# A change to a kernel

A Trainium2 kernel in raw Bass. Each change is traced through the code before it is run; then its result is given, and at the end why.

## The inputs

From the reference program:

~~~python
D_MODEL = 1024
BATCH = 1
SEQ = 1024
DEPTH = 1
N_META = 16
HG_HEADS = 8
HG_DK = 128
HG_DV = D_MODEL // HG_HEADS
HG_KWIDTH = HG_HEADS * HG_DK
HG_VWIDTH = HG_HEADS * HG_DV
CHUNK = 64
SUB = 16
POOL_WINDOWS = (2, 4, 8, 16)
POOL_GROUPS = len(POOL_WINDOWS)
POOL_WIDTH = D_MODEL
POOL_GDIM = POOL_WIDTH // POOL_GROUPS
EPS = 1e-6
IN_SIZES = (HG_KWIDTH, HG_KWIDTH, HG_VWIDTH, HG_VWIDTH, POOL_WIDTH, POOL_WIDTH, D_MODEL, D_MODEL)
IN_COLS = sum(IN_SIZES)
kernel_name = 'hybrid_hgrn2_pool_block'
_drawn_inputs = setup_inputs
def setup_inputs(seed: int = 0) -> dict:
    key = jax.random.key(seed)
    ks = jax.random.split(key, 13)
    nrm = jax.random.normal
    d = D_MODEL
    f32 = jnp.float32
    return {
        'x': nrm(ks[0], (BATCH, SEQ, d), f32),
        'meta_tokens': nrm(ks[1], (N_META, d), f32),
        'norm_w': 1.0 + 0.02 * nrm(ks[2], (DEPTH, d), f32),
        'w_in': nrm(ks[3], (DEPTH, d, IN_COLS), f32) * d ** -0.5,
        'b_in': 0.01 * nrm(ks[4], (DEPTH, IN_COLS), f32),
        'lb_logits': 0.1 * nrm(ks[5], (DEPTH + 1, HG_KWIDTH), f32),
        'hg_norm_w': 1.0 + 0.02 * nrm(ks[6], (DEPTH, HG_VWIDTH), f32),
        'pool_w': nrm(ks[7], (DEPTH, POOL_GROUPS, POOL_GDIM, POOL_GDIM), f32) * POOL_GDIM ** -0.5,
        'pool_scale': 1.0 + 0.02 * nrm(ks[8], (DEPTH, POOL_WIDTH), f32),
        'w_down_hg': nrm(ks[9], (DEPTH, HG_VWIDTH, d), f32) * HG_VWIDTH ** -0.5,
        'w_down_pool': nrm(ks[10], (DEPTH, POOL_WIDTH, d), f32) * POOL_WIDTH ** -0.5,
        'w_out': nrm(ks[11], (DEPTH, d, d), f32) * d ** -0.5,
        'final_norm_w': 1.0 + 0.02 * nrm(ks[12], (d,), f32),
    }
def setup_inputs(seed=0):
    import zlib
    import numpy as np
    out = dict(_drawn_inputs(seed))
    spreads = {}
    factors = {'meta_tokens': 4.583,
     'norm_w': 3.662,
     'b_in': 6.119,
     'hg_norm_w': 8.0,
     'pool_scale': 8.0,
     'final_norm_w': 2.89}
    for name, (base, spread) in spreads.items():
        noise = np.random.default_rng([zlib.crc32(name.encode()), seed]).standard_normal(out[name].shape)
        drawn = base * np.exp(spread * noise) if base else spread * noise
        out[name] = jnp.asarray(drawn.astype(out[name].dtype))
    for name, factor in factors.items():
        out[name] = (out[name] * factor).astype(out[name].dtype)
    return out
~~~

## The kernel

This version passes the check below. Parts that the changes do not touch are left out, as marked.

~~~python
from contextlib import ExitStack
import concourse.bass as bass
from concourse import mybir
ALU = mybir.AluOpType
ACT = mybir.ActivationFunctionType
AX = mybir.AxisListType
F32 = mybir.dt.float32
F32R = mybir.dt.float32r
U8 = mybir.dt.uint8
P = 128
D = 1024
NK = D // P
SEQ = 1024
META = 16
# ... lines 15 to 19 left out
HALF = 512
KH = NK // 2
# ... lines 22 to 24 left out
PRODUCTS = 7
S1, S2, S3, S4 = range(4)
SUM_OF = {2: S2, 3: S1, 4: S3, 5: S4}
R_B11, R_B21, R_V6, R_V5, R_V7, R_B22, R_V4 = range(7)
# ... lines 29 to 44 left out
PAIRS = pair_table()
N_PAIRS = len(PAIRS)
P_POOL, P_MM, P_MH, P_DH, P_DP = 18, 26, 28, 32, 36
LAST = N_PAIRS - 1
# ... lines 49 to 61 left out
SPILLED = [(p, x) for p in range(N_PAIRS) for x in range(4) if PAIRS[p][1 + QUARTERS[x][0]][0] in (MP, MH)]
SPILL_AT = {key: n + 1 for n, key in enumerate(k for k in SPILLED if k[1] < 3)}
STORES_OF = {key: sum(1 for k in SPILLED[:n + 1] if k[1] == key[1]) for n, key in enumerate(SPILLED)}
# ... lines 65 to 77 left out
    for kind, first, second in PAIRS:
# ... lines 79 to 85 left out
class Steps:
    def __init__(self, eng, sem):
        self.eng, self.sem, self.n = eng, sem, 0
    def mark(self, instruction):
        instruction.then_inc(self.sem, 1)
        self.n += 1
    def settle(self):
        self.eng.wait_ge(self.sem, self.n)
def hybrid_block(nc, x, meta, norm_w, wstream, pool_w, b_in, lb_logits, hg_norm_w, pool_scale, final_norm_w, out):
    names = ExitStack()
    with names:
# ... lines 97 to 114 left out
        S = {n: names.enter_context(nc.semaphore(n)) for n in sem_names}
        tokens = x
        here = [16512]
        def at(name, shape, dtype, offset=None):
            size = 4 if dtype != U8 else 1
            for n in shape[1:]:
                size *= n
            if offset is None:
                offset = here[0]
                here[0] += (size + 31) // 32 * 32
            assert offset + size <= 229368, (name, offset + size)
            return nc.alloc_sbuf_tensor_at(name, shape, dtype, offset=offset)
# ... lines 127 to 137 left out
        R_AT = here[0]
        r_hi = [at(f"r_hi{n}", [P, KH, HALF], F32R, R_AT + n * 16384) for n in range(7)]
        r_lo = [at(f"r_lo{n}", [P, KH, HALF], F32R, R_AT + n * 16384 + 8192) for n in range(7)]
        b11_whole = at("b11_whole", [P, KH, HALF], F32, R_AT + R_V4 * 16384)
# ... lines 142 to 154 left out
        work = here[0]
# ... lines 156 to 180 left out
        xin = at("xin", [P, 3, D], F32, scratch)
        nw = at("nw", [P, D], F32, scratch + 12288)
        hrow = at("hrow", [P, 2, D], F32, scratch + 16384)
# ... lines 184 to 191 left out
        x_rs = at("x_rs", [P, 16], F32)
# ... lines 193 to 198 left out
        p_hi = at("p_hi", [P, 2, SEQ], F32R)
        p_lo = at("p_lo", [P, 2, SEQ], F32R)
# ... lines 201 to 203 left out
        pg = at("pg", [P, 2, SEQ], F32)
        pgs = [at(f"pgs{n}", [P, HALF], F32) for n in range(2)]
        b11, b12, b21, b22, v5 = (at(f"stage{n}", [P, KH, HALF], F32, work + 8192 * n) for n in range(5))
        STAGED = {R_B11: b11, R_B21: b21, R_V6: b11, R_V5: v5, R_V7: b12, R_B22: b22, R_V4: b21}
        side = work + 5 * 8192
# ... lines 209 to 220 stand in the diff
        zz = at("zz", [P, CHUNKS, HALF], F32, ring_at)
        xr = at("xr", [P, 2, HALF], F32, snaps_at)
        zsq = at("zsq", [P, HALF], F32, snaps_at + 4096)
        row = at("row", [P, 2, D], F32, work)
        z1 = at("z1", [P, 2, HALF], F32, work + 8192)
        fnw = at("fnw", [P, D], F32, work + 12288)
        z_ss = at("z_ss", [P, 2, CHUNKS], F32, work + 53248)
        z_ms = at("z_ms", [P, CHUNKS], F32, work + 53248 + 64)
        z_rs = at("z_rs", [P, CHUNKS], F32, work + 53248 + 96)
# ... lines 230 to 237 left out
        a_dram = nc.dram_tensor("a_spill", [NK, 2, P, HALF], F32, kind="Internal").ap()
        c_dram = nc.dram_tensor("c_spill", [NK, 2, P, HALF], F32, kind="Internal").ap()
# ... lines 240 to 245 left out
        spill_stored = tuple(S[f"spill_stored{n}"] for n in range(4))
        c_stored = tuple(S[f"c_stored{n}"] for n in range(4))
        g_loaded = (S["g_loaded0"], S["g_loaded1"])
        part_stored = tuple(S[f"part_stored{n}"] for n in range(4))
# ... lines 250 to 256 left out
        def quarter(p, n, t):
            kind = PAIRS[p][0]
# ... lines 259 to 301 left out
        def pool_area_free(eng):
            for n in (0, 2):
                eng.wait_ge(spill_stored[n], 16 * STORES_OF[17, n])
            for n in (1, 3):
                eng.wait_ge(spill_stored[n], 16 * STORES_OF[16, n])
            for t in range(2):
                eng.wait_ge(a_stored[t], 16 * HEADS)
        def uu_free(eng):
            eng.wait_ge(S["o_mm"], HEADS)
            for n in range(4):
                eng.wait_ge(spill_stored[n], 16 * STORES_OF[16, n])
# ... lines 313 to 317 left out
        def _(sp):
            def load_raw(b):
                if b >= RAWS:
                    p, n = divmod(b - RAWS, 2)
                    if p < N_PAIRS:
                        sp.wait_ge(S["sums_made"], 4 * p + 4)
                        sp.wait_ge(S["w_lo"], POS[p, 6 if n else 1] + 1)
                    else:
                        sp.wait_ge(S["wo_lo"], b - RAWS - 2 * N_PAIRS + 1)
                sp.dma_start(raw[b % RAWS][:, :], wstream[b]).then_inc(raw_loaded[b % RAWS], 16)
            def load_x(i):
                if i >= 3:
                    sp.wait_ge(S["h_row"], i - 2)
                sp.dma_start(xin[:, i % 3, :], tokens[(i - 1) * P:i * P, :]).then_inc(x_loaded[i % 3], 16)
            sp.dma_start(xin[0:META, 0, :], meta[:, :]).then_inc(x_loaded[0], 16)
# ... lines 333 to 343 left out
            def load_gate(u):
                n, t = QUARTERS[u % 4]
                after(sp, S["part_made"], u - 1)
                sp.wait_ge(spill_stored[u % 4], 16 * STORES_OF[P_MH + u // 4, u % 4])
                sp.dma_start(gate_in[u % 2][:, :], gate_dram[MH][2 * (u // 4) + n, t]).then_inc(g_loaded[u % 2], 16)
# ... lines 349 to 357 stand in the diff
                sp.dma_start(pt_in[u % 3][:, :], part_dram[blk, t]).then_inc(sp_loaded[u % 3], 16)
            for b in range(3, 2 * N_PAIRS + 8):
                load_raw(b)
                p, n = divmod(b - 2, 2)
                if n == 1 and P_DH <= p < N_PAIRS:
                    for u in range(4):
                        if p < P_DP:
                            load_gate(4 * (p - P_DH) + u)
                        else:
                            load_merge(4 * (p - P_DP) + u)
            for n, t in enumerate(T_ORDER):
                sp.wait_ge(S["row_left_done"], n + 1)
                sp.wait_ge(S["row_right_done"], n + 1)
                sp.dma_start(out[t * P:(t + 1) * P, :], row[:, n % 2, :]).then_inc(row_stored[n % 2], 16)
            for s in range(2):
                sp.wait_ge(row_stored[s], 16 * (CHUNKS // 2))
        @block.gpsimd
        def _(pool):
# ... lines 376 to 380 left out
            for n in range(2):
                steps.mark(pool.affine_select(out=stack[:, :], in_=stack[:, :], compare_op=ALU.not_equal, fill=1.0,
                                              base=-n * META, pattern=[[-1, META]], channel_multiplier=1))
                steps.settle()
# ... lines 385 to 388 left out
            for dst, src in params:
                pool.dma_start(dst, src).then_inc(S["params_loaded"], 16)
            for i in range(CHUNKS + 1):
                rows = META if i == 0 else P
# ... lines 393 to 406 stand in the diff
                                              pattern=pattern, channel_multiplier=channel))
            level0 = mask1[:, 0:2, :].rearrange("p a (b j) -> p (a b) j", j=2)
            odd = mask1[:, 3, :]
            halves = [(m, mask1[:, n, :].rearrange("p (b j) -> p b j", j=1 << m), lo, hi)
                      for m, n, lo, hi in ((1, 2, 0, 1), (2, 4, 0, 3), (3, 5, 4, 7), (3, 6, 0, 3), (4, 7, 0, 15))]
            steps.settle()
# ... lines 413 to 416 left out
            steps.settle()
# ... lines 418 to 431 left out
            def store_spill(p, x):
# ... lines 433 to 439 left out
                pool.dma_start(gate_dram[mat][blk, t], quarter(p, n, t)).then_inc(spill_stored[x], 16)
# ... lines 441 to 452 left out
            for g in range(4):
                after(pool, S["pw_lo"], g)
                pool.dma_start(pw[:, :], pool_w[g]).then_inc(S["pw_loaded"], 16)
                for k in range(4):
                    pool.wait_ge(S["c_made"], 4 * g + k + 1)
# ... lines 458 to 489 stand in the diff
                x = u % 4
                n, t = QUARTERS[x]
# ... lines 492 to 503 stand in the diff
                pool.dma_start(xr[:, v % 2, :], tokens[t * P:(t + 1) * P, n * HALF:(n + 1) * HALF]) \
                    .then_inc(xr_loaded[v % 2], 16)
            def z_rstd(n):
# ... lines 507 to 509 left out
            pool.wait_ge(S["added"], ADDED[LAST, 12])
# ... lines 511 to 521 left out
        def _(act):
            steps = Steps(act, S["act_step"])
            act.dma_start(nw[:, :], norm_w[0:1, :].to_broadcast([P, D])).then_inc(S["norm_row_loaded"], 16)
            act.dma_start(logits[:, :, :], lb_logits[:, :, :]).then_inc(S["logits_loaded"], 16)
            def high(o):
# ... lines 527 to 533 left out
                act.activation(w_hi[o % RING][:, :], operand(o), ACT.Copy).then_inc(S["w_hi"], 1)
# ... lines 535 to 540 left out
            def banks_of(i, rows):
                return [b[:, :].rearrange("p (k t) -> p k t", k=KH)[:, :, 0:rows] for b in h_banks[i % 2]]
            def meta_tile():
                act.wait_ge(S["h_tr"], 1)
                lower, upper = banks_of(0, META)
                act.activation(hmf[:, 0], lower, ACT.Copy)
                act.activation(hmf[:, 1], upper, ACT.Copy).then_inc(S["hm_copied"], 1)
            def meta_high():
                act.wait_ge(S["hm_made"], 1)
                act.activation(hm[:, :, :, 0:META], hmf[:, :, :, :], ACT.Copy).then_inc(S["hm_hi"], 1)
            def first_tile(i):
# ... lines 552 to 560 stand in the diff
                lower, upper = banks_of(i, P)
                c = slice((i - 5) * P, (i - 4) * P)
                act.activation(r_lo_f[R_B22][:, :, c], lower, ACT.Copy).then_inc(S["h_copied"], 1)
                act.activation(r_hi[R_B22][:, :, c], upper, ACT.Copy).then_inc(S["h_hi"], 1)
            def v_high(i):
                c = slice((i - 5) * P, (i - 4) * P)
                for n, v in enumerate((R_V5, R_V7, R_V6, R_V4)):
                    act.wait_ge(S["v_made"], 4 * (i - 5) + n + 1)
                    act.activation(r_hi[v][:, :, c], r_lo_f[v][:, :, c], ACT.Copy).then_inc(S["v_hi"], 1)
# ... lines 570 to 588 left out
            def last_quarter(p):
                kind, g = PAIRS[p][0], (p - P_POOL) // 2
                act.wait_ge(S["mm_done"], POS[p, 6] + 1)
                src, dst, b = bank_of(p, 6)[:, :], quarter(p, 1, 0), bias_of(p, 1)
# ... lines 593 to 595 left out
                elif kind in ("QG", "MG"):
                    r = p // 2 - 1
                    act.wait_ge(S["h_row"], CHUNKS + 1)
# ... lines 599 to 613 left out
                elif kind in ("QM", "MM", "MH"):
                    if p == 1:
                        act.wait_ge(S["h_tr"], CHUNKS + 1)
# ... lines 617 to 622 left out
                    else:
                        act.wait_ge(spill_stored[3], 16 * STORES_OF[p - 1, 3])
                    ins = act.activation(dst, src, ACT.Sigmoid, bias=b, scale=-1.0)
                elif kind == "DH":
                    if p == P_DH:
                        act.wait_ge(spill_stored[3], 16 * STORES_OF[p - 1, 3])
                    else:
                        act.wait_ge(part_stored[3], 16 * (p - P_DH))
                    ins = leave(dst, src, b, -1.0)
                else:
                    act.wait_ge(S["r_lo"], 10 if p == P_DP else 14)
# ... lines 634 to 650 left out
            def meta_copy(p, n):
# ... lines 652 to 654 left out
                act.activation(mt[:, :], acc[3 - n][0:2 * META, 0:P], ACT.Copy).then_inc(S["mt_copied"], 1)
# ... lines 656 to 669 left out
            def during(p, i):
                if i == 0:
                    if p - 1 in META_AT:
                        meta_copy(p - 1, 1)
                    extra(p - 1, 2)
                    last_quarter(p - 1)
                elif i == 1:
                    copy_first(p)
                elif i == 2:
                    if p in META_AT:
                        meta_copy(p, 0)
                elif i == 3:
                    copy_second(p)
                    if p - 1 in META_AT:
                        meta_place(p - 1, 1)
                    extra(p, 0)
                elif i == 4:
                    copy_fifth(p)
                elif i == 5 and p in META_AT:
                    meta_place(p, 0)
                elif i == 6:
                    extra(p, 1)
                if POS[p, i] + 3 < N_PROD:
                    high(POS[p, i] + 3)
# ... lines 694 to 775 left out
            act.activation(mask[:, :, :], mask1[:, :, :], ACT.Copy).then_inc(S["masks_spread"], 1)
# ... lines 777 to 809 left out
            def pooled_high(g, k):
# ... lines 811 to 813 left out
                act.activation(p_hi[:, k, :], tmp, ACT.Copy).then_inc(S["p_hi"], 1)
            def pool_weights_high(g):
                act.wait_ge(S["pw_loaded"], 16 * g + 16)
                after(act, S["mix_mm"], 4 * g)
                act.activation(pw_hi[:, :], pw[:, :], ACT.Copy).then_inc(S["pw_hi"], 1)
            def load_stage(f):
                src = (a_dram, c_dram)[f]
                for dst, half, t in ((b11, 0, 0), (b12, 0, 1), (b22, 1, 1), (b21, 1, 0)):
                    act.dma_start(dst[:, :, :], src[4 * half:4 * half + 4, t].rearrange("k p t -> p k t")) \
                        .then_inc(S["stage_loaded"], 16)
            for p in range(P_POOL, P_MH):
                for i in range(PRODUCTS):
# ... lines 826 to 832 left out
                    elif i == 3 and p == P_MM + 1:
                        side_area_free(act)
                        for x in range(4):
                            act.wait_ge(spill_stored[x], 16 * STORES_OF[P_MM, x])
                        load_stage(0)
            def operand_high(f, i):
                act.wait_ge(S["mm_done"], POS[(P_DH, P_DP)[f] - 1, i] + 1)
                if i in (R_V6, R_V5, R_V7, R_V4):
                    act.wait_ge(S["stage_made"], 4 * f + {R_V5: 1, R_V7: 2, R_V6: 3, R_V4: 4}[i])
                else:
                    act.wait_ge(S["stage_loaded"], 64 * f + 64)
                act.activation(r_hi[i][:, :, :], STAGED[i][:, :, :], ACT.Copy).then_inc(S["r_hi"], 1)
            for p in range(P_MH, LAST):
                for i in range(PRODUCTS):
# ... lines 847 to 851 left out
                    elif p == P_DH + 1 and i == 0:
                        act.wait_ge(S["r_lo"], 7)
                        load_stage(1)
            def out_high(q):
                n, k = divmod(q, 4)
                b = 2 * N_PAIRS + q
                act.wait_ge(raw_loaded[b % RAWS], 16 * (b // RAWS + 1))
                act.wait_ge(S["mm_done"], POS[LAST, 0] + 1 if n == 0 else N_PROD)
                act.activation(wo_hi[n][:, 2 * k:2 * k + 2, :], raw[b % RAWS][:, :].rearrange("p (k n) -> p k n", k=2),
                               ACT.Copy).then_inc(S["wo_hi"], 1)
            def m_high(k, t):
                n = M_SPLIT_AT[k, t]
                act.wait_ge(S["m_made"], M_MADE[k, t])
                if k < 6:
                    act.wait_ge(S["mm_done"], POS[LAST, 2 + k // 2] + 1)
                s = slice(t * HALF, (t + 1) * HALF)
                act.activation(m_hi[k][:, s], m[k][:, s], ACT.Copy).then_inc(S["m_hi"], 1)
            during(LAST, 0)
            during(LAST, 1)
            out_high(0)
            during(LAST, 2)
            out_high(1)
            during(LAST, 3)
# ... lines 875 to 888 stand in the diff
            for k in range(8):
                m_high(k, 0)
            def square_z(v):
# ... lines 892 to 894 left out
                src = zz[:, t, :] if n == 0 else z1[:, v % 2, :]
                act.activation(zsq[:, :], src, ACT.Square, accum_out=z_ss[:, n, t:t + 1]).then_inc(S["z_squared"], 1)
            for v in range(2 * CHUNKS):
                if v < 4:
                    out_high(4 + v)
# ... lines 900 to 908 left out
        def _(pe):
# ... lines 910 to 920 left out
            def operands_ready(p, i):
                pe.wait_ge(S["w_lo"], POS[p, i] + 1)
                if p == 0 and i < 2:
                    pe.wait_ge(S["h_lo"], 4)
                elif p == 0 and i == 5:
                    pe.wait_ge(S["h_lo"], CHUNKS)
                elif p == 0:
                    pe.wait_ge(S["v_lo"], 12 + {3: 1, 4: 2, 2: 3, 6: 4}[i])
                elif p in (P_DH, P_DP):
                    pe.wait_ge(S["r_lo"], 7 * ((p - P_DH) // 4) + i + 1)
# ... lines 931 to 1010 left out
            def v_transposes(r):
                p = fv(r)
                pe.wait_ge(S["added"], ADDED[p, 22])
                pe.wait_ge(S["c21_done"], p + 1)
                pe.wait_ge(S["meta_placed"], META_AT[p] + 2)
                pe.wait_ge(S["level_done"], r * STEPS + 2)
                after(pe, S["a_made"], 2 * r)
                for c in range(CHUNKS):
                    pe.transpose(misc[c // 4][:, (c % 4) * P:(c % 4 + 1) * P],
                                 vt[:, META + c * P:META + (c + 1) * P], ident[:, :])
                pe.transpose(small[0:META, VM], vt[:, 0:META], ident[:, :]).then_inc(S["v_tr"], 1)
            def step(r, i):
                m = STEP_LEVEL[i]
                if m:
                    pe.wait_ge(S["level_done"], r * STEPS + i)
                else:
                    pe.wait_ge(S["prepared"], r + 1)
                if m == 2:
                    pe.wait_ge(S["v_copied"], r + 1)
                for c in range(CHUNKS):
                    s, ks = slice(c * P, (c + 1) * P), slice(META + c * P, META + (c + 1) * P)
                    if m < 2:
                        q = ek[:, s] if m == 0 else \
                            qx[:, :, s].rearrange("p a (b h j) -> p a b h j", h=2, j=2)[:, :, :, 1, :]
                        ins = pe.matmul((lev, small)[c // 4][:, (c % 4) * P:(c % 4 + 1) * P], kt[:, ks], q,
                                        start=True, stop=True)
                        continue
                    if m == 2:
                        ins = pe.matmul((levels, miscs)[c // 4][:, c // 2 % 2, c % 2 * 192:(c % 2 + 1) * 192], kt[:, ks],
                                        qq[:, c, :], start=True, stop=True)
                        continue
                    halves = 1 if m == LEVELS - 1 else 2
                    rows, n = P // halves - (1 << m), 64 // halves
                    q = level_view(qt[:, s], m, 1).rearrange("p (g b) j -> p g b j", g=halves)
                    for h in range(halves):
                        s0, o = h * 64, c * 64 + h * n
                        ins = pe.matmul(lev[s0:s0 + rows, o:o + n], kt[:, META + c * P + s0:META + c * P + s0 + rows],
                                        q[:, h], start=True, stop=True)
                ins.then_inc(S["level_mm"], 1)
# ... lines 1050 to 1108 left out
            for j in range(1, HEADS + 1):
                r = j - 1
                for n in range(2 * PRODUCTS):
                    p, i = fv(j) + n // PRODUCTS, n % PRODUCTS
                    if n == 2:
                        step(r, 1)
                    elif n == 8:
                        step(r, 3)
                    elif n == 9:
                        step(r, 4)
                    elif n == 10:
                        step(r, 5)
                    elif n == 11:
                        k_transposes(r)
                    elif n == 12:
# ... lines 1124 to 1138 stand in the diff
                    if i == 4 and p % 2 == 0 and P_POOL < p <= P_MM:
                        mixing((p - P_POOL) // 2 - 1)
                    half(p, i, 0)
                    if p == P_POOL and i == 3:
                        o_transposes(HEADS - 1)
                    half(p, i, 1)
            for v in range(2 * CHUNKS):
                n, t = v // CHUNKS, T_ORDER[v % CHUNKS]
                half_t = t // 4
                if v < 4:
                    pe.wait_ge(S["c21_done"], N_PAIRS)
                    pe.wait_ge(S["added"], ADDED[LAST, 12])
# ... lines 1151 to 1162 left out
        def _(dve):
            steps = Steps(dve, S["vec_step"])
            steps.mark(dve.memset(att[:, :], 0.0))
            def x_mean(i):
                rows = META if i == 0 else P
                dve.wait_ge(S["x_squared"], i + 1)
                dve.tensor_scalar(x_ms[0:rows, i:i + 1], x_ss[0:rows, i:i + 1], 1.0 / D, EPS, ALU.mult, ALU.add) \
                    .then_inc(S["x_mean"], 1)
            def h_row(i):
                rows = META if i == 0 else P
                dve.wait_ge(S["x_rstd"], i + 1)
                after(dve, S["h_tr"], i - 1)
                dve.scalar_tensor_tensor(hrow[0:rows, i % 2, :], xin[0:rows, i % 3, :], x_rs[0:rows, i:i + 1],
                                         nw[0:rows, :], ALU.mult, ALU.mult).then_inc(S["h_row"], 1)
# ... lines 1177 to 1187 stand in the diff
                upper = banks_of(i)[1]
                k = 4 * (i - 5)
                dve.tensor_tensor(r_lo_f[R_V5][:, :, c], b11_whole[:, :, c], r_lo_f[R_B22][:, :, c], ALU.subtract) \
                    .then_inc(S["v_made"], 1)
                dve.tensor_tensor(r_lo_f[R_V7][:, :, c], upper, r_lo_f[R_B22][:, :, c], ALU.subtract) \
                    .then_inc(S["v_made"], 1)
                dve.wait_ge(S["v_made"], k + 1)
# ... lines 1195 to 1204 stand in the diff
                    dve.wait_ge(S["v_hi"], 4 * (i - 5) + n + 1)
                    dve.tensor_tensor(r_lo[v][:, :, c], r_lo_f[v][:, :, c], r_hi[v][:, :, c].bitcast(F32), ALU.subtract) \
                        .then_inc(S["v_lo"], 1)
            def low(o):
                dve.wait_ge(S["w_hi"], o + 1)
                dve.tensor_tensor(w_lo[o % RING][:, :], operand(o), w_hi[o % RING][:, :].bitcast(F32), ALU.subtract) \
                    .then_inc(S["w_lo"], 1)
            def weight_sums(p):
                for n in range(2):
                    dve.wait_ge(raw_loaded[(2 * p + n) % RAWS], raw_count(p, n))
                a11, a12, a21, a22 = raw_half(p, 0, 0), raw_half(p, 0, 1), raw_half(p, 1, 0), raw_half(p, 1, 1)
                done = S["sums_made"]
                dve.tensor_tensor(sums[S1][:, :], a21, a22, ALU.add).then_inc(done, 1)
                dve.tensor_tensor(sums[S3][:, :], a11, a21, ALU.add).then_inc(done, 1)
                dve.wait_ge(done, 4 * p + 1)
                dve.tensor_tensor(sums[S2][:, :], sums[S1][:, :], a11, ALU.add).then_inc(done, 1)
                dve.wait_ge(done, 4 * p + 3)
                dve.tensor_tensor(sums[S4][:, :], sums[S2][:, :], a12, ALU.add).then_inc(done, 1)
            def quarter_free(p, x):
                kind, g = PAIRS[p][0], (p - P_POOL) // 2
# ... lines 1225 to 1229 left out
                elif kind == "QM" and n == 1:
                    dve.wait_ge(S["h_tr"], CHUNKS + 1)
# ... lines 1232 to 1239 left out
                elif (kind == "U" or p == P_MM) and x == 0:
                    dve.wait_ge(S["window_made"], 2 * g)
                elif p == P_POOL + 1 and x == 0:
                    pool_area_free(dve)
                elif kind == "PG":
                    after(dve, c_stored[2 * n + t], 16 * g)
                elif p == P_MM + 1 and x == 0:
# ... lines 1247 to 1254 stand in the diff
                quarter_free(p, 0)
                dve.wait_ge(S["mm_done"], POS[p, 1] + 1)
                dve.wait_ge(S["copied"], COPIED[p, 1])
                dve.tensor_tensor(quarter(p, 0, 0), bank_of(p, 1)[:, :], first[:, :], ALU.add).then_inc(S["added"], 1)
            def add_22(p):
                quarter_free(p, 1)
                dve.wait_ge(S["mm_done"], POS[p, 4] + 1)
                dve.wait_ge(S["copied"], COPIED[p, 5])
                dve.scalar_tensor_tensor(quarter(p, 1, 1), bank_of(p, 4)[:, :], -1.0, fifth[:, :], ALU.mult,
                                         ALU.add).then_inc(S["added"], 1)
            def add_12(p):
                quarter_free(p, 2)
                dve.wait_ge(S["mm_done"], POS[p, 5] + 1)
                dve.wait_ge(S["copied"], COPIED[p, 2])
                dve.tensor_tensor(quarter(p, 0, 1), bank_of(p, 5)[:, :], second[:, :], ALU.add).then_inc(S["added"], 1)
            def ahead(p, i):
                if POS[p, i] + 3 < N_PROD:
                    low(POS[p, i] + 3)
            def prepare(r):
# ... lines 1274 to 1276 left out
                dve.tensor_tensor(qt, qr, fg[:, META:L], ALU.mult).then_inc(S["qt_made"], 1)
# ... lines 1278 to 1315 left out
            def level(r, m):
# ... lines 1317 to 1330 left out
                if m == 1:
                    steps.mark(ins)
                    if r == 0:
                        for x in (1, 3):
                            dve.wait_ge(spill_stored[x], 16)
# ... lines 1336 to 1399 left out
            def mean_o(r):
# ... lines 1401 to 1403 left out
                dve.tensor_scalar(o_ms[:, :], o_ss[:, :], 1.0 / P, EPS, ALU.mult, ALU.add).then_inc(S["o_mean"], 1)
# ... lines 1405 to 1419 left out
            def gated_o(r):
                dve.wait_ge(S["gate_done"], 2 * r + 2)
                dve.wait_ge(S["o_tr"], r + 1)
                for q in range(2):
                    g = gt[:, q * HALF:(q + 1) * HALF]
                    dve.tensor_tensor(g, misc[q][:, :], g, ALU.mult).then_inc(S["a_made"], 1)
            x_mean(0)
            dve.wait_ge(S["norm_row_loaded"], 16)
# ... lines 1428 to 1433 left out
            dve.tensor_tensor(hmf[:, 2], hmf[:, 1], hmf[:, 0], ALU.subtract).then_inc(S["hm_made"], 1)
# ... lines 1435 to 1439 left out
            h_row(4)
            dve.wait_ge(S["hm_hi"], 1)
            dve.tensor_tensor(hm[:, :, :, META:2 * META], hmf[:, :, :, :], hm[:, :, :, 0:META].bitcast(F32), ALU.subtract) \
# ... lines 1443 to 1445 left out
            steps.mark(dve.tensor_tensor(lmax[:, :], logits[:, 0, :], logits[:, 1, :], ALU.max))
            steps.settle()
            for n in range(2):
# ... lines 1449 to 1465 stand in the diff
            add_11(0)
            v_low(7)
            weight_sums(0)
            v_low(8)
            low(4)
            add_11(1)
            low(5)
            low(6)
            low(7)
# ... lines 1475 to 1481 left out
            dve.tensor_scalar(one_minus_lb[:, :], lb[:, :], -1.0, 1.0, ALU.mult, ALU.add).then_inc(S["lb_made"], 1)
# ... lines 1483 to 1541 left out
            def during(p, i):
                if i == 2:
                    add_11(p)
                elif i == 5:
                    add_22(p)
                elif i == 6:
                    add_12(p)
                ahead(p, i)
                if i == 5 and p < LAST:
                    weight_sums(p + 1)
            def window_adds(g, k, n0, n1):
# ... lines 1553 to 1560 left out
                for n in range(n0, min(n1, WINDOWS[g].bit_length() - 1)):
                    lo, step = (2 << n) - 1, 1 << n
                    src, dst = bufs[(n - 1) % 2][:, :] if n else uu[:, k, :], bufs[n % 2]
# ... lines 1564 to 1576 left out
            def pool_weights_low(g):
                dve.wait_ge(S["pw_hi"], g + 1)
                dve.tensor_tensor(pw_lo[:, :], pw[:, :], pw_hi[:, :].bitcast(F32), ALU.subtract).then_inc(S["pw_lo"], 1)
# ... lines 1580 to 1589 left out
            def mixed(g, k):
# ... lines 1591 to 1593 left out
                dve.tensor_tensor(v, mix_banks[k], v, ALU.mult).then_inc(S["c_made"], 1)
# ... lines 1595 to 1635 left out
                    else:
                        window_adds(g, 1, 2, 3)
                        pool_gate(g, 1)
            def operand_low(f, i):
# ... lines 1640 to 1650 stand in the diff
                dve.wait_ge(g_loaded[u % 2], 16 * (u // 2 + 1))
                dve.tensor_tensor(zq[x][:, :], zq[x][:, :], gate_in[u % 2][:, :], ALU.mult).then_inc(S["part_made"], 1)
            def merged(p, x):
                u = 4 * (p - P_DP) + x
# ... lines 1655 to 1657 left out
                steps.mark(dve.tensor_tensor(v, v, sp_in[u % 3][:, :], ALU.mult))
                steps.settle()
                dve.tensor_tensor(v, v, pt_in[u % 3][:, :], ALU.add).then_inc(S["m_made"], 1)
            def use(p, x):
                if PAIRS[p][0] == "DH":
# ... lines 1663 to 1673 stand in the diff
                    elif i == 5:
# ... lines 1675 to 1680 stand in the diff
                dve.wait_ge(S["wo_hi"], q + 1)
                dve.wait_ge(S["mm_done"], POS[LAST, 1] + 1 if n == 0 else N_PROD)
                ks = slice(2 * k, 2 * k + 2)
                dve.tensor_tensor(wo_lo[n][:, ks, :], raw[b % RAWS][:, :].rearrange("p (k n) -> p k n", k=2),
                                  wo_hi[n][:, ks, :].bitcast(F32), ALU.subtract).then_inc(S["wo_lo"], 1)
            def m_low(k, t):
                dve.wait_ge(S["m_hi"], M_SPLIT_AT[k, t])
                s = slice(t * HALF, (t + 1) * HALF)
# ... lines 1689 to 1715 stand in the diff
                m_low(k, 0)
            def z_of(v):
                n, t = v // CHUNKS, T_ORDER[v % CHUNKS]
                return zz[:, t, :] if n == 0 else z1[:, v % 2, :]
            def add_residual(v):
# ... lines 1721 to 1723 left out
                dve.tensor_tensor(z_of(v), acc[v % 4][:, :], xr[:, v % 2, :], ALU.add).then_inc(S["z_done"], 1)
            def finish_rows(n):
                t = T_ORDER[n]
                dve.wait_ge(S["z_squared"], n + 1)
                dve.tensor_tensor(zz[:, t, :], zz[:, t, :], fnw[:, 0:HALF], ALU.mult).then_inc(S["z_weighted"], 1)
# ... lines 1729 to 1736 left out
                dve.scalar_tensor_tensor(row[:, n % 2, HALF:D], z1[:, n % 2, :], z_rs[:, one], fnw[:, HALF:D],
                                         ALU.mult, ALU.mult).then_inc(S["row_right_done"], 1)
# ... lines 1739 to 1778 left out
~~~

## The check

Each version is built for the chip and then run in the instruction-level simulator with its race detector on. The run must end, and the outputs must be finite and agree with the reference within bounds. A version can fail by a data race, a semaphore race, a deadlock, NaN or inf, wrong values, a read of memory that it has not written, or a refusal by the build. The simulator fills memory that was never written with NaN and refuses most reads of bytes that still belong to an earlier tile.

## Change 1, to the kernel above

~~~diff
--- before.py
+++ after.py
@@ -209,12 +209,12 @@
         zu = [at(f"zu{n}", [P, HALF], F32, work + 1536 + 2048 * n) for n in range(4)]
         zq = [at(f"zq{n}", [P, HALF], F32, side + 2048 * n) for n in range(4)]
         gate_in = [at(f"gate_in{n}", [P, HALF], F32, side + 8192 + 2048 * n) for n in range(2)]
-        sp_in = [at(f"sp_in{n}", [P, HALF], F32, side + 2048 * n) for n in range(3)]
-        pt_in = [at(f"pt_in{n}", [P, HALF], F32, side + 6144 + 2048 * n) for n in range(3)]
+        sp_in = [at(f"sp_in{n}", [P, HALF], F32, side - 8192 + 2048 * n) for n in range(3)]
+        pt_in = [at(f"pt_in{n}", [P, HALF], F32, side + (-2048, 8192, 10240)[n]) for n in range(3)]
         m = [at(f"m{n}", [P, SEQ], F32, work + 4096 * n) for n in range(NK)]
         m_hi = [at(f"m_hi{n}", [P, SEQ], F32R, R_AT + (2 + n // 2) * 16384 + n % 2 * 8192) for n in range(6)]
         m_lo = [at(f"m_lo{n}", [P, SEQ], F32R, R_AT + (2 + n // 2) * 16384 + n % 2 * 8192 + 4096) for n in range(6)]
-        m_hi += [at(f"m_hi{n}", [P, SEQ], F32R, work + 4 * 8192 + (n - 6) * 4096) for n in (6, 7)]
+        m_hi += [at(f"m_hi{n}", [P, SEQ], F32R, side + (n - 6) * 4096) for n in (6, 7)]
         m_lo += [at(f"m_lo{n}", [P, SEQ], F32R, sums_at + (n - 6) * 4096) for n in (6, 7)]
         wo_hi = [at(f"wo_hi{n}", [P, NK, HALF], F32R, R_AT + (0, 5)[n] * 16384) for n in range(2)]
         wo_lo = [at(f"wo_lo{n}", [P, NK, HALF], F32R, R_AT + (1, 6)[n] * 16384) for n in range(2)]
@@ -349,9 +349,10 @@
             def load_merge(u):
                 n, t = QUARTERS[u % 4]
                 if u == 0:
-                    for k in range(4):
-                        sp.wait_ge(spill_stored[k], 16 * STORES_OF[P_DH - 1, k])
-                        sp.wait_ge(part_stored[k], 64)
+                    sp.wait_ge(S["r_lo"], 7 + R_V5 + 1)
+                elif u == 1:
+                    sp.wait_ge(S["part_made"], 16)
+                sp.wait_ge(part_stored[u % 4], 16 * (u // 4 + 1))
                 after(sp, S["m_made"], u - 2)
                 blk = 2 * (u // 4) + n
                 sp.dma_start(sp_in[u % 3][:, :], gate_dram[MP][blk, t]).then_inc(sp_loaded[u % 3], 16)
@@ -393,14 +394,6 @@
                 pool.wait_ge(S["x_mean"], i + 1)
                 pool.tensor_tensor(x_rs[0:rows, i:i + 1], x_ms[0:rows, i:i + 1], minus_half[0:rows, 0:1],
                                    ALU.pow).then_inc(S["x_rstd"], 1)
-                if i >= 5:
-                    pool.wait_ge(S["norm_row_loaded"], 16)
-                    pool.wait_ge(S["x_rstd"], i + 1)
-                    pool.wait_ge(S["h_tr"], i - 1)
-                    steps.mark(pool.tensor_scalar(hrow[:, i % 2, :], xin[:, i % 3, :], x_rs[:, i:i + 1], None, ALU.mult))
-                    steps.settle()
-                    pool.tensor_tensor(hrow[:, i % 2, :], hrow[:, i % 2, :], nw[:, :], ALU.mult) \
-                        .then_inc(S["h_row"], 1)
             steps.mark(pool.memset(mask1[:, :, :], 1.0))
             def keep(mask, base, channel, pattern):
                 steps.mark(pool.affine_select(out=mask, in_=mask, compare_op=ALU.is_ge, fill=0.0, base=base,
@@ -458,32 +451,7 @@
                     after(pool, c_stored[k], 16 * g)
                     pool.dma_start(c_dram[2 * g + k // 2, k % 2],
                                    pg[:, k // 2, (k % 2) * HALF:(k % 2 + 1) * HALF]).then_inc(c_stored[k], 16)
-            def stage_sum(f, v):
-                if v == R_V5:
-                    pool.wait_ge(S["stage_loaded"], 64 * f + 64)
-                    ins = pool.tensor_tensor(v5[:, :, :], b11[:, :, :], b12[:, :, :], ALU.subtract)
-                elif v == R_V7:
-                    pool.wait_ge(S["stage_made"], 4 * f + 1)
-                    ins = pool.tensor_tensor(b12[:, :, :], b22[:, :, :], b12[:, :, :], ALU.subtract)
-                elif v == R_V6:
-                    pool.wait_ge(S["r_lo"], 7 * f + 1)
-                    steps.mark(pool.tensor_tensor(b11[:, :, :], v5[:, :, :], b22[:, :, :], ALU.add))
-                    steps.settle()
-                    ins = pool.tensor_scalar(b11[:, :, :], b11[:, :, :], -1.0, None, ALU.mult)
-                else:
-                    pool.wait_ge(S["stage_made"], 4 * f + 3)
-                    pool.wait_ge(S["r_lo"], 7 * f + 2)
-                    steps.mark(pool.tensor_tensor(b21[:, :, :], b11[:, :, :], b21[:, :, :], ALU.add))
-                    steps.settle()
-                    ins = pool.tensor_scalar(b21[:, :, :], b21[:, :, :], -1.0, None, ALU.mult)
-                ins.then_inc(S["stage_made"], 1)
             for p in range(P_MM, P_DH):
-                if p == P_DH - 2:
-                    stage_sum(0, R_V5)
-                    stage_sum(0, R_V7)
-                elif p == P_DH - 1:
-                    stage_sum(0, R_V6)
-                    stage_sum(0, R_V4)
                 for x in range(4):
                     store_spill(p, x)
             for u in range(16):
@@ -492,12 +460,6 @@
                 pool.wait_ge(S["part_made"], u + 1)
                 after(pool, part_stored[x], 16 * (u // 4))
                 pool.dma_start(part_dram[2 * (u // 4) + n, t], zq[x][:, :]).then_inc(part_stored[x], 16)
-                if u == 7:
-                    stage_sum(1, R_V5)
-                    stage_sum(1, R_V7)
-                elif u == 11:
-                    stage_sum(1, R_V6)
-                    stage_sum(1, R_V4)
             def residual(v):
                 n, t = v // CHUNKS, T_ORDER[v % CHUNKS]
                 after(pool, S["z_done"], v - 1)
@@ -552,9 +514,8 @@
                 act.wait_ge(S["h_tr"], i + 1)
                 lower, upper = banks_of(i, P)
                 c = slice((i - 1) * P, i * P)
-                act.activation(r_hi[R_B11][:, :, c], lower, ACT.Copy)
-                act.activation(r_hi[R_B21][:, :, c], upper, ACT.Copy).then_inc(S["h_hi"], 1)
-                act.activation(b11_whole[:, :, c], lower, ACT.Copy)
+                act.activation(r_hi[R_B11][:, :, c], lower, ACT.Copy).then_inc(S["h_hi"], 1)
+                act.activation(r_hi[R_B21][:, :, c], upper, ACT.Copy)
                 act.activation(r_lo_f[R_V4][:, :, c], upper, ACT.Copy).then_inc(S["h_copied"], 1)
             def second_tile(i):
                 act.wait_ge(S["h_tr"], i + 1)
@@ -875,14 +836,14 @@
             m_high(0, 1)
             m_high(1, 1)
             during(LAST, 4)
-            out_high(2)
             m_high(2, 1)
             m_high(3, 1)
-            out_high(3)
             during(LAST, 5)
             m_high(4, 1)
             m_high(5, 1)
+            out_high(2)
             m_high(7, 1)
+            out_high(3)
             during(LAST, 6)
             m_high(6, 1)
             last_quarter(LAST)
@@ -1124,15 +1085,15 @@
                         k_times_v(r)
                     elif n == 13:
                         outputs(r)
+                    elif n == 5:
+                        v_transposes(r)
+                    elif n == 6:
+                        step(r, 2)
                     half(p, i, 0)
                     if n == 0:
                         step(r, 0)
                     elif n == 3 and r:
                         o_transposes(r - 1)
-                    elif n == 4:
-                        v_transposes(r)
-                    elif n == 5:
-                        step(r, 2)
                     half(p, i, 1)
             for p in range(P_POOL, N_PAIRS):
                 for i in range(PRODUCTS):
@@ -1177,11 +1138,14 @@
             def banks_of(i):
                 return [b[:, :].rearrange("p (k t) -> p k t", k=KH) for b in h_banks[i % 2]]
             def first_low(i):
+                c = slice((i - 1) * P, i * P)
+                lower, upper = banks_of(i)
+                dve.wait_ge(S["h_hi"], i)
+                dve.tensor_tensor(r_lo[R_B11][:, :, c], lower, r_hi[R_B11][:, :, c].bitcast(F32), ALU.subtract)
+                dve.tensor_copy(b11_whole[:, :, c], lower)
                 dve.wait_ge(S["h_copied"], i)
-                c = slice((i - 1) * P, i * P)
-                for v, src in zip((R_B11, R_B21), banks_of(i)):
-                    ins = dve.tensor_tensor(r_lo[v][:, :, c], src, r_hi[v][:, :, c].bitcast(F32), ALU.subtract)
-                ins.then_inc(S["h_lo"], 1)
+                dve.tensor_tensor(r_lo[R_B21][:, :, c], upper, r_hi[R_B21][:, :, c].bitcast(F32), ALU.subtract) \
+                    .then_inc(S["h_lo"], 1)
             def second_sums(i):
                 dve.wait_ge(S["h_hi"], i)
                 c = slice((i - 5) * P, (i - 4) * P)
@@ -1195,10 +1159,10 @@
                 dve.scalar_tensor_tensor(r_lo_f[R_V6][:, :, c], upper, -1.0, r_lo_f[R_V5][:, :, c], ALU.mult,
                                          ALU.subtract).then_inc(S["v_made"], 1)
                 dve.wait_ge(S["v_made"], k + 3)
+                dve.tensor_tensor(r_lo[R_B22][:, :, c], upper, r_hi[R_B22][:, :, c].bitcast(F32), ALU.subtract) \
+                    .then_inc(S["h_lo"], 1)
                 dve.scalar_tensor_tensor(r_lo_f[R_V4][:, :, c], r_lo_f[R_V6][:, :, c], -1.0, r_lo_f[R_V4][:, :, c],
                                          ALU.mult, ALU.subtract).then_inc(S["v_made"], 1)
-                dve.tensor_tensor(r_lo[R_B22][:, :, c], upper, r_hi[R_B22][:, :, c].bitcast(F32), ALU.subtract) \
-                    .then_inc(S["h_lo"], 1)
             def v_low(i):
                 c = slice((i - 5) * P, (i - 4) * P)
                 for n, v in enumerate((R_V5, R_V7, R_V6, R_V4)):
@@ -1247,8 +1211,11 @@
                     side_area_free(dve)
                 elif kind == "MH" or p == P_DH:
                     dve.wait_ge(spill_stored[x], 16 * STORES_OF[p - 1, x])
-                elif p == P_DP:
+                elif p == P_DP and x == 0:
                     dve.wait_ge(S["stage_made"], 8)
+                    dve.wait_ge(S["r_lo"], 7 + R_V6 + 1)
+                elif kind == "DP":
+                    dve.wait_ge(S["r_lo"], 7 + R_V6 + 1 if p == P_DP else 14)
                 elif kind == "DH":
                     dve.wait_ge(part_stored[x], 16 * (p - P_DH))
             def add_11(p):
@@ -1449,17 +1416,21 @@
                 ins = dve.tensor_tensor(lexp[:, n, :], logits[:, n, :], lmax[:, :], ALU.subtract)
             ins.then_inc(S["lb_shifted"], 1)
             first_low(3)
-            low(0)
+            h_row(5)
             x_mean(6)
             first_low(4)
+            h_row(6)
+            low(0)
             low(1)
             x_mean(7)
             second_sums(5)
+            h_row(7)
             low(2)
             x_mean(8)
             second_sums(6)
+            h_row(8)
+            low(3)
             v_low(5)
-            low(3)
             second_sums(7)
             v_low(6)
             second_sums(8)
@@ -1640,11 +1611,21 @@
                 dve.wait_ge(S["r_hi"], 7 * f + i + 1)
                 dve.tensor_tensor(r_lo[i][:, :, :], STAGED[i][:, :, :], r_hi[i][:, :, :].bitcast(F32), ALU.subtract) \
                     .then_inc(S["r_lo"], 1)
-            def rebuild(p, i):
-                if p in (P_DH - 1, P_DP - 1) and i in (1, 2, 4, 6):
-                    operand_low((p + 1 - P_DH) // 4, {1: 0, 2: 1, 4: 2, 6: 3}[i])
-                elif p in (P_DH, P_DP) and i < 3:
-                    operand_low((p - P_DH) // 4, 4 + i)
+            def stage_sum(f, v):
+                if v == R_V5:
+                    dve.wait_ge(S["stage_loaded"], 64 * f + 64)
+                    ins = dve.tensor_tensor(v5[:, :, :], b11[:, :, :], b12[:, :, :], ALU.subtract)
+                elif v == R_V7:
+                    dve.wait_ge(S["stage_made"], 4 * f + 1)
+                    ins = dve.tensor_tensor(b12[:, :, :], b22[:, :, :], b12[:, :, :], ALU.subtract)
+                elif v == R_V6:
+                    dve.wait_ge(S["r_lo"], 7 * f + 1)
+                    ins = dve.scalar_tensor_tensor(b11[:, :, :], v5[:, :, :], -1.0, b22[:, :, :], ALU.mult, ALU.subtract)
+                else:
+                    dve.wait_ge(S["stage_made"], 4 * f + 3)
+                    dve.wait_ge(S["r_lo"], 7 * f + 2)
+                    ins = dve.scalar_tensor_tensor(b21[:, :, :], b11[:, :, :], -1.0, b21[:, :, :], ALU.mult, ALU.subtract)
+                ins.then_inc(S["stage_made"], 1)
             def gated_part(p, x):
                 u = 4 * (p - P_DH) + x
                 dve.wait_ge(S["added"] if x < 3 else S["c21_done"], ADDED[p, (11, 22, 12)[x]] if x < 3 else p + 1)
@@ -1663,11 +1644,59 @@
                     gated_part(p, x)
                 elif PAIRS[p][0] == "DP":
                     merged(p, x)
-            for p in range(P_MH, LAST):
+            def change(f):
+                p = (P_DH, P_DP)[f] - 1
+                q = p + 1
+                ahead(p, 0)
+                use(p - 1, 3)
+                ahead(p, 1)
+                operand_low(f, R_B11)
+                ahead(p, 2)
+                stage_sum(f, R_V6)
+                add_11(p)
+                ahead(p, 3)
+                use(p, 0)
+                operand_low(f, R_B21)
+                ahead(p, 4)
+                add_22(p)
+                ahead(p, 5)
+                stage_sum(f, R_V4)
+                ahead(p, 6)
+                add_12(p)
+                use(p, 1)
+                weight_sums(q)
+                use(p, 2)
+                ahead(q, 0)
+                operand_low(f, R_V6)
+                ahead(q, 1)
+                operand_low(f, R_V5)
+                use(p, 3)
+                ahead(q, 2)
+                operand_low(f, R_V7)
+                ahead(q, 3)
+                operand_low(f, R_B22)
+                add_11(q)
+                add_22(q)
+                operand_low(f, R_V4)
+                ahead(q, 4)
+                ahead(q, 5)
+                ahead(q, 6)
+                add_12(q)
+                weight_sums(q + 1)
+                use(q, 0)
+            for p in range(P_MH, P_DH - 1):
                 for i in range(PRODUCTS):
                     during(p, i)
-                    rebuild(p, i)
-                    if i == 0:
+                    if p == P_DH - 2 and i in (1, 3):
+                        stage_sum(0, R_V5 if i == 1 else R_V7)
+            change(0)
+            for p in (P_DH + 1, P_DH + 2):
+                for i in range(PRODUCTS):
+                    during(p, i)
+                    if i == 0 and p == P_DH + 1:
+                        for x in (1, 2, 3):
+                            use(p - 1, x)
+                    elif i == 0:
                         use(p - 1, 3)
                     elif i == 2:
                         use(p, 0)
@@ -1675,6 +1704,28 @@
                         use(p, 1)
                     elif i == 6:
                         use(p, 2)
+                    elif p == P_DH + 2:
+                        if i == 1:
+                            stage_sum(1, R_V5)
+                        elif i == 3:
+                            stage_sum(1, R_V7)
+            change(1)
+            for i in range(PRODUCTS):
+                during(P_DP + 1, i)
+                if i in (0, 1, 3):
+                    use(P_DP, (i + 3) // 2)
+                elif i == 4:
+                    use(P_DP + 1, 0)
+                elif i == 6:
+                    use(P_DP + 1, 1)
+            for i in range(PRODUCTS):
+                during(P_DP + 2, i)
+                if i < 2:
+                    use(P_DP + 1, 2 + i)
+                elif i == 3:
+                    use(P_DP + 2, 0)
+                elif i == 6:
+                    use(P_DP + 2, 1)
             def out_low(q):
                 n, k = divmod(q, 4)
                 b = 2 * N_PAIRS + q
@@ -1689,27 +1740,28 @@
                 dve.tensor_tensor(m_lo[k][:, s], m[k][:, s], m_hi[k][:, s].bitcast(F32), ALU.subtract) \
                     .then_inc(S["m_lo"], 1)
             during(LAST, 0)
+            use(LAST - 1, 2)
+            during(LAST, 1)
             use(LAST - 1, 3)
-            during(LAST, 1)
             during(LAST, 2)
-            use(LAST, 0)
             out_low(0)
             during(LAST, 3)
-            out_low(1)
+            use(LAST, 0)
             m_low(0, 1)
             m_low(1, 1)
+            out_low(1)
             during(LAST, 4)
             m_low(2, 1)
             m_low(3, 1)
             during(LAST, 5)
             use(LAST, 1)
-            out_low(2)
-            out_low(3)
             m_low(4, 1)
             m_low(5, 1)
-            m_low(7, 1)
+            out_low(2)
             during(LAST, 6)
             use(LAST, 2)
+            m_low(7, 1)
+            out_low(3)
             m_low(6, 1)
             use(LAST, 3)
             for k in range(8):
~~~

### Trace

**Step 1. The hunks in order.**
- Buffers: `sp_in`, `pt_in` and `m_hi` 6 and 7 change SBUF offsets around `side`.
- `load_merge`: spill waits give way to `r_lo`, `part_made` and per-slot `part_stored` waits.
- Pool: the `h_row` rows for `i >= 5` leave, and `stage_sum` leaves with its eight calls.
- ACT `first_tile`: `h_hi` moves to the first activation, and the `b11_whole` copy leaves.
- ACT tail: `out_high(2)` and `out_high(3)` move later.
- PE: `v_transposes(r)` moves from n=4 to n=5, and `step(r, 2)` to the start of n=6.
- DVE: `first_low`, the order inside `second_sums`, `quarter_free` for DP, and the prelude with `h_row(5..8)`.
- DVE: `stage_sum` arrives, `rebuild` goes, a new `change(f)` appears, and the late loops and the tail are reordered.

**Step 2. `first_low` and `first_tile`.** Does DVE read `lower` or `r_hi[R_B11]` too early? It waits for `h_hi` >= i, which the activation writing `r_hi[R_B11]` raises on completion. ACT then reads only `upper`, a different bank. DVE touches `upper` after `h_copied` >= i, which the last ACT read raises. `dve.tensor_copy(b11_whole...)` is a legal PSUM read into SBUF. The DVE reader of `b11_whole` is `second_sums(i)`, on the columns of tile i-4. The printed path from `h_lo` back to PE's bank reuse is left out. What is printed is that `second_sums` waits for `h_hi` >= i, and that `h_row(i)` itself waits for earlier transposes; tile i cannot be transposed before `h_row(i)`. No fault is visible.

**Step 3. `second_sums`.** `r_lo[R_B22]` replaces the bytes of `r_lo_f[R_B22]`, last read by V5 and V7, and `v_made` k+3 has been waited for. The V4 instruction, now after `h_lo`, reads no PSUM bank, so raising `h_lo` earlier frees nothing it still needs. Closed.

**Step 4. The prelude.** Can `h_row(5..8)` on DVE wait on something behind it?
- `h_row(6)` needs `x_rstd` 7, from `x_mean(6)`, which is earlier in the list, and `h_tr` 5, already implied by `first_low(4)`.
- `h_row(7)` needs tile 5 transposed, and `second_sums(5)` stands before it.
- `h_row(8)` needs tile 6, and `second_sums(6)` stands before it.
- `load_x(8)` needs `h_row` >= 6, so `h_row(5)`, long issued.

Pool's `x_rstd` now waits only for `x_mean`. The count of `h_row` is still one per tile, now from one engine. No cycle is visible.

**Step 5. PE moves.** Both moved calls come later than before, so their own waits are easier. They now follow `half(p, 4, 1)` and `half(p, 5, 1)`, whose first halves had already been issued before the old places. The bodies of `half` and the DVE head schedule are left out. Nothing printed makes a second half wait on `v_tr` or on step 2.

**Step 6. `stage_sum` arithmetic.** V6 becomes `(v5 * -1) - b22`, which is -(v5 + b22), as before. V4 becomes `(b11 * -1) - b21`, which is the old value also. The order of increments is V5, V7, V6, V4, matching `operand_high`'s `{R_V5: 1, R_V7: 2, R_V6: 3, R_V4: 4}`. For f=0, V5 and V7 are made in pair 30 at i=1 and i=3, and they need `stage_loaded` 64, loaded from pair 27. Closed.

**Step 7. `change(0)` by hand.** p = 31 and q = 32. PE runs `for i in range(PRODUCTS)` inside `for p in range(P_POOL, N_PAIRS)`, so positions here are consecutive, and `ahead(p, i)` does `low(POS[p, i] + 3)`.
- `ahead(31, 0)` is low of (31,3); `ahead(31, 1)` is (31,4); then B11 low raises `r_lo` to 1.
- `ahead(31, 2)` is (31,5); `stage_sum(0, R_V6)` has `r_lo` 1 and brings `stage_made` to 3.
- `add_11(31)`; `ahead(31, 3)` is (31,6); B21 low brings `r_lo` to 2.
- `ahead(31, 4)` is (32,0) and `ahead(31, 5)` is (32,1), which use raw weights.
- `stage_sum(0, R_V4)` has its waits met: `stage_made` 4.
- `ahead(31, 6)` is (32,2).

**Step 8. Which weight does (32,2) use?** `SUM_OF = {2: S2, 3: S1, 4: S3, 5: S4}`: product 2 takes sum S2 of pair 32. Who makes it? `weight_sums(32)`. In `during` it ran at `i == 5`, directly after `ahead(p, 5)`, so `low` of (p+1,2) at i=6 came after it. In `change` the lines run `ahead(p, 6)`, `add_12(p)`, `use(p, 1)`, `weight_sums(q)`. So the sums are behind the `low` that needs them, on the same engine. Pair 30's loop ended with `weight_sums(31)`, so nothing earlier makes pair 32's sums.

**Step 9. Does `low` really stop?** `low(o)` begins with `dve.wait_ge(S["w_hi"], o + 1)`. That increment is ACT's `high(o)`, reading `operand(o)`, here `sums[S2]`. The waits of `high` are left out. If it waits on `sums_made` for pair 32, as it must in order to read sums that DVE writes, ACT waits for DVE's `weight_sums(32)`, and DVE waits for ACT's `w_hi`. The DVE queue is strict FIFO (the Trainium skill, PSUM page), so `weight_sums` cannot pass the blocked wait. Without such a wait, ACT would split pair 31's stale S2, which would be a wrong value instead.

**Step 10. Could the position be otherwise?** The prelude issues `low(0..3)` before `weight_sums(0)` and `low(4)` after, with `add_11(1)` early. That fits (0,0), (0,1), (1,0), (1,1), (0,2), an interleave of the first two pairs only. Later pairs follow PE's printed order. `load_raw` also frees a pair's halves at products 1 and 6, which agrees. The finding stands, and the same order recurs at `ahead(q, 6)` before `weight_sums(q + 1)`.

**Step 11. Remaining places.** The moved `sp_in`, `pt_in` and `m_hi`, the DP waits and the tail are all met after pair 32's product 2, so they cannot be reached first.

**Step 12. Weighing.** The `change(0)` cycle holds on every schedule: DVE at the `low` of (32,2) waits for ACT, and ACT at the `high` of (32,2) waits for the sums that DVE issues afterwards. No earlier fault is visible in the prelude or the heads. The forecast is a hang near pair 31, with the unseen waits of `high` the only reservation.

Verdict before the run: it deadlocks (chance of passing: 5 in 100).

### Result

The version deadlocked.

~~~text
DeadlockException: Deadlock detected!
simulate(): machine quiescent with 6 timeline(s) still parked — deadlock:
  Core 0: DVE waits for ACT, ACT waits for DVE.
  Core 0: DVE is stuck at I-11545 (TensorTensor, kernel.py:1174): w_hi (Sem135) is 226 and must be >= 227. ACT I-2670 (Activation, kernel.py:496) would add 1, but comes 1 instruction after I-2669, where ACT is stuck; 53 more instructions would add to it.
  Core 0: ACT is stuck at I-2669 (EventSemaphore, just before kernel.py:496): sums_made (Sem134) is 128 and must be >= 131. DVE I-11552 (TensorTensor, kernel.py:1181) would add 1, but comes 4 instructions after I-11545, where DVE is stuck; 31 more instructions would add to it.
  Core 0: SP is stuck at I-413 (EventSemaphore, just before kernel.py:327): sums_made (Sem134) is 128 and must be >= 132. DVE I-11552 (TensorTensor, kernel.py:1181) would add 1, but comes 4 instructions after I-11545, where DVE is stuck; 31 more instructions would add to it.
  Core 0: PE is stuck at I-8104 (EventSemaphore, just before kernel.py:874): copied (Sem140) is 96 and must be >= 97. ACT I-2687 (Activation, kernel.py:548) would add 1, but comes 12 instructions after I-2669, where ACT is stuck; 23 more instructions would add to it.
  Core 0: PL is stuck at I-866 (EventSemaphore, just before kernel.py:433): spill_made (Sem169) is 23 and must be >= 24. ACT I-2675 (Activation, kernel.py:600) would add 1, but comes 4 instructions after I-2669, where ACT is stuck.
~~~

## Trying a fix

Steps 8 and 9 found it: I-11545 is the `low` of product 226 = 7*32 + 2, needing `w_hi` 227; ACT wants `sums_made` 131 and has 128. A repair must put `weight_sums(q)` ahead of `ahead(p, 6)`, as in `during`, and `weight_sums(q + 1)` ahead of `ahead(q, 6)`.

~~~diff
--- before.py
+++ after.py
@@ -1661,9 +1661,9 @@
                 add_22(p)
                 ahead(p, 5)
+                weight_sums(q)
                 stage_sum(f, R_V4)
                 ahead(p, 6)
                 add_12(p)
                 use(p, 1)
-                weight_sums(q)
                 use(p, 2)
                 ahead(q, 0)
@@ -1681,7 +1681,7 @@
                 ahead(q, 4)
                 ahead(q, 5)
+                weight_sums(q + 1)
                 ahead(q, 6)
                 add_12(q)
-                weight_sums(q + 1)
                 use(q, 0)
             for p in range(P_MH, P_DH - 1):
~~~

Both calls now follow `ahead` 5, as in `during`; the pair's last sum was split at `ahead` 2, so nothing live is overwritten. The raw halves of pair 37 need `part_made` 14, which `use(35, 1)` supplies earlier. Counts stay the same. The remaining risk is a second fault in the moved `sp_in`, `pt_in`, `m_hi` buffers or the tail, never reached so far; by the printed waits they look closed. Chance of passing: 84 in 100.

The patched version passed the check.

The run confirms that the moved `weight_sums` calls remove the deadlock and that no second fault showed behind it in the simulator; the patched version was not run on a chip. The patch cures the fault. It gives up placing the sums after `add_12` and `use(p, 1)`, and `stage_sum(f, R_V4)` now follows the first of them. No run tested the second hunk alone, so its need rests on the code.

## Why change 1 failed

A look-ahead `low` needs its weight sum issued earlier on the DVE queue. The rule comes from the code and the message: an increment that stands behind the wait that needs it never comes. Before the change `during` protected these lines, with `weight_sums(p + 1)` at `i == 5`, after `ahead(p, 5)` and before `ahead(p, 6)`. The ScalarE and VectorE queues are strict FIFO, so a chip would hang too (not run).

The trace in hindsight. Steps 7 to 9 decided it, with the right cause. Step 8 has one slip: "Pair 30's loop ended with `weight_sums(31)`"; `during` issues it at i=5, and i=6 follows, which leaves the finding intact.

Step 9 assumed the left-out wait of `high`; the message shows that ACT does wait for the sums, so the stale-S2 alternative is out. Step 10's reading of the product order was an inference from the prelude; the stop at `w_hi` fits 7p + i for pair 32. Steps 2 and 5 rested partly on left-out lines. The second fault in step 10, `ahead(q, 6)` before `weight_sums(q + 1)`, was not reached by the failing run and is absent from the patched version, which passed.

To carry over. When a per-iteration schedule is unrolled by hand and work is looked up a fixed distance ahead, compute which operand each look-ahead call takes. If its producer is on the same in-order queue, check that it is issued earlier; if it is on another queue, check that it does not wait for something issued behind the look-ahead call.
